# A change to a kernel

A Trainium2 kernel in raw Bass for eight cores. Each change is traced through the code before it is run; then its result is given, and at the end why.

## The inputs

From the reference program:

~~~python
D_MODEL = 1024
BATCH = 16
SEQ = 256
DEPTH = 2
DEC_BATCH = 4
DEC_SEQ = 1024
PAST_LEN = 512
GRID_W = 64
MIX_WIDTH = 1024
MLA_HEADS = 4
NOPE_DIM = 128
ROPE_DIM = 64
V_DIM = 128
QK_DIM = NOPE_DIM + ROPE_DIM
MLA_WIDTH = MLA_HEADS * V_DIM
Q_LORA = 384
KV_LORA = 256
POOL_GROUPS = 4
POOL_GROUP_DIM = 64
POOL_WIDTH = POOL_GROUPS * POOL_GROUP_DIM
POOL_WINDOWS = (2, 4, 8, 16)
CONV_WIDTH = 256
CONV_K = 3
IN_SPLITS = (Q_LORA, KV_LORA, ROPE_DIM, MLA_WIDTH, POOL_WIDTH, POOL_WIDTH,
             CONV_WIDTH, CONV_WIDTH, CONV_WIDTH, CONV_WIDTH)
IN_WIDTH = sum(IN_SPLITS)
ROPE_BASE = 10000.0
AXIS_DIM = ROPE_DIM // 2
Q_BLOCK = 128
ATTN_SCALE = QK_DIM ** -0.5
EPS = 1e-6
def setup_inputs(seed: int = 0) -> dict:
    key = jax.random.key(seed)
    ks = jax.random.split(key, 24)
    f32 = jnp.float32
    nrm = lambda k, s, sc: jax.random.normal(k, s, f32) * sc
    gain = lambda k, s: 1.0 + 0.1 * jax.random.normal(k, s, f32)
    return {
        "x_prompt": nrm(ks[0], (BATCH, SEQ, D_MODEL), 1.0),
        "x_sample": nrm(ks[1], (DEC_BATCH, DEC_SEQ, D_MODEL), 1.0),
        "cache_ckv": nrm(ks[2], (DEC_BATCH, DEPTH, PAST_LEN, KV_LORA), 1.0),
        "cache_krope": nrm(ks[3], (DEC_BATCH, DEPTH, PAST_LEN, ROPE_DIM), 1.0),
        "c": nrm(ks[4], (DEC_BATCH, D_MODEL), 1.0),
        "c_ctx": nrm(ks[5], (D_MODEL,), 1.0),
        "w_mod": nrm(ks[6], (DEPTH, D_MODEL, 3 * D_MODEL), 0.5 * D_MODEL ** -0.5),
        "b_mod": nrm(ks[7], (DEPTH, 3 * D_MODEL), 0.02),
        "g_norm": gain(ks[8], (DEPTH, D_MODEL)),
        "w_in": nrm(ks[9], (DEPTH, D_MODEL, IN_WIDTH), D_MODEL ** -0.5),
        "g_q": gain(ks[10], (DEPTH, Q_LORA)),
        "w_uq": nrm(ks[11], (DEPTH, Q_LORA, MLA_HEADS * QK_DIM), Q_LORA ** -0.5),
        "g_kv": gain(ks[12], (DEPTH, KV_LORA)),
        "w_ukv": nrm(ks[13], (DEPTH, KV_LORA, MLA_HEADS * (NOPE_DIM + V_DIM)), KV_LORA ** -0.5),
        "pool_w": nrm(ks[14], (DEPTH, POOL_GROUPS, POOL_GROUP_DIM, POOL_GROUP_DIM), POOL_GROUP_DIM ** -0.5),
        "pool_s": gain(ks[15], (DEPTH, POOL_WIDTH)),
        "conv_w": nrm(ks[16], (DEPTH, CONV_K, CONV_WIDTH), CONV_K ** -0.5),
        "w_out": nrm(ks[17], (DEPTH, MIX_WIDTH, D_MODEL), MIX_WIDTH ** -0.5),
        "g_final": gain(ks[18], (D_MODEL,)),
    }
~~~

## The kernel

This version passes the check below. Parts that the changes do not touch are left out, as marked.

~~~python
import contextlib
import numpy as np
import concourse.bass as bass
import concourse.mybir as mybir
from concourse.bass_utils import run_bass_kernel_spmd
F32 = mybir.dt.float32
BF = mybir.dt.bfloat16
AF = mybir.ActivationFunctionType
ALU = mybir.AluOpType
D = 1024
T = 1024
NKEY = 1536
DEPTH = 2
IN_W = 2816
ATTN_SCALE = 192 ** -0.5
EPS = 1e-6
BIG = 1.0e30
NU = 32
WIN_LOADS = [
    (0, 512, [("cq", 0, 0), ("cq", 1, 128), ("cq", 2, 256), ("ckv", 0, 384)]),
    (512, 512, [("ckv", 1, 512), ("kr", 0, 640), ("gm", 0, 768), ("gm", 1, 896)]),
    (1024, 512, [("gm", 2, 1024), ("gm", 3, 1152), ("px", 0, 1280)]),
# ... lines 23 to 26 left out
CHUNK = {(kind, idx): (li, col - c0, w) for li, (c0, w, chunks) in enumerate(WIN_LOADS) for kind, idx, col in chunks}
CONST_A = ("cvec", "b_modT", "g_normT")
CONST_B = ("g_qT", "g_kvT", "pool_sT", "conv_wT", "g_finalT", "convfix")
RING_ORDER = {0: (1, 2, 0), 1: (0, 1, 2)}
GATE_ROW = {"gm": 0, "gp": 4, "gc": 6}
W_CONV, W_SQ, W_PX, W_CKV, W_KR, W_RS, W_ROPE, W_ALL = 0, 3088, 5648, 6672, 8720, 9744, 11792, 12816
def win_slot(l, li):
    return RING_ORDER[l][li % 3]
def wout_slot(l, ob):
    return RING_ORDER[l][ob]
def mod_pieces(l):
    if l == 0:
        return [(0, j) for j in range(16, 24)] + [(1, j) for j in range(8)]
    return [(1, j) for j in range(16, 24)]
def all_pieces():
    return [p for l in range(DEPTH) for p in mod_pieces(l)]
OPENING = [("cq", 0, 0), ("cq", 0, 1), ("cq", 1, 0), ("cq", 1, 1), ("cq", 2, 0), ("cq", 2, 1), ("ckv", 0, 0)]
def stage_steps(l):
    if l == 0:
        steps = [("win",) + tile for tile in OPENING]
        steps += [("win",) + tile for tile in (("ckv", 0, 1), ("ckv", 1, 0), ("ckv", 1, 1), ("kr", 0, 0), ("kr", 0, 1))]
    else:
        steps = [("win", "cq", 0, 0), ("xst", 1), ("win", "cq", 1, 0), ("xn", 1)]
        steps += [("win", kind, idx, 0) for kind, idx in (("cq", 2), ("ckv", 0), ("ckv", 1), ("kr", 0))]
        steps += [("win", kind, idx, 1) for kind, idx in (("cq", 0), ("cq", 1), ("cq", 2), ("ckv", 0), ("ckv", 1), ("kr", 0))]
    steps += [("win", "gm", 0, 0), ("win", "gm", 0, 1), ("nq", 0), ("nq", 1), ("nkv", 0), ("nkv", 1), ("norms",)]
    for idx in (1, 2, 3):
        steps += [("win", "gm", idx, 0), ("win", "gm", idx, 1), ("kn", idx - 1, 0)]
    steps += [("px", jp) for jp in range(4)] + [("kn", 3, 0)]
    prep = []
    for i in range(16):
        h, half = i // 4, i // 2 % 2
        prep.append(("qn" if i % 2 == 0 else "qr", h, half))
        if i % 2 == 1:
            prep.append(("kn", i // 4, 1 + i // 2 % 2))
        if i % 4 == 3:
            prep.append(("pool", 0, i // 4))
    conv = []
    n = 0
    for li in (3, 4, 5):
        for kind, idx, _ in WIN_LOADS[li][2]:
            for half in range(2):
                if kind == "cc" and idx == 1 and half == 0:
                    steps += conv
                    conv = []
                steps.append(("win", kind, idx, half))
                if kind == "cb" and half == 1:
                    conv += [("conv", idx, k) for k in range(7)]
                for _ in range(1 + n % 2):
                    if prep:
                        steps.append(prep.pop(0))
                    if conv:
                        steps.append(conv.pop(0))
                n += 1
    late = [("pooly", 0, 0), ("pooly", 0, 1)] + [("pool", 1, g) for g in range(4)] + [("pooly", 1, 0), ("pooly", 1, 1)]
    late = prep + late
    for kt in range(12):
        steps.append(("v", kt))
        if conv:
            steps.append(conv.pop(0))
        if late and kt > 0:
            steps.append(late.pop(0))
    steps += late + conv
    pieces = mod_pieces(l)
    out, n, due = [], 0, 0
    for s in steps:
        out.append(s)
        if s[0] in ("win", "px"):
            n += 1
            if n > (26 if l == 0 else 16):
                due += 6 if l == 0 else 3
            if due >= 8 and pieces:
                due -= 8
                out.append(("mod",) + pieces.pop(0))
    return out + [("mod",) + p for p in pieces]
def unit(u):
    return u // 16, u // 4 % 4, (u // 16) * 4 + u % 4
def pool_terms(j, g):
    terms = [(j, (0 if j == 0 else 4 if j == 7 else 8 if j % 2 == 0 else 12) + g)]
    if j > 0:
        terms.append((j - 1, (24 if (j - 1) in (1, 3, 5) else 16) + g))
    if j < 7:
        terms.append((j + 1, (28 if j in (1, 3, 5) else 20) + g))
    return terms
class Marks:
    def __init__(self, known, sems):
        self.known, self.sems = known, sems
        self.made, self.count, self.passed = {}, {}, {}
    def sig(self, sem, *names, by=1):
        self.count[sem] = self.count.get(sem, 0) + by
        for n in names:
            self.made[n] = (sem, self.count[sem])
        return self.sems[sem] if self.known else self.sems["any"]
    def at(self, eng, *names):
        if not self.known:
            return [(self.sems["any"], 1)]
        best = {}
        for n in names:
            if n is not None:
                sem, v = self.known[n]
                best[sem] = max(best.get(sem, 0), v)
        out = []
        for sem, v in best.items():
            if self.passed.get((eng, sem), 0) < v:
                self.passed[(eng, sem)] = v
                out.append((self.sems[sem], v))
        return out
class Banks:
    def __init__(self):
        self.of, self.held, self.turn = {}, {}, 0
    def take(self, tile, n=8, bank=None):
        if bank is None:
            bank = self.turn % n
            self.turn += 1
        before = self.held.get(bank)
        self.held[bank] = tile
        self.of[tile] = bank
        return bank, (None if before is None else ("free", before))
def build_once(known, names):
    nc = bass.Bass("TRN2", target_bir_lowering=False)
    dr = {}
    def din(name, shape):
        dr[name] = nc.dram_tensor(name, list(shape), F32, kind="ExternalInput").ap()
    def dout(name, shape):
        dr[name] = nc.dram_tensor(name, list(shape), F32, kind="ExternalOutput").ap()
# ... lines 152 to 160 left out
    with contextlib.ExitStack() as stack:
        def sb(name, shape, dt):
            return stack.enter_context(nc.sbuf_tensor(name, list(shape), dt))
# ... lines 164 to 198 left out
        vtok = hT[:, :, :].rearrange("p a b -> p (a b)")[:, 0:6144]
# ... lines 200 to 221 left out
        psS = [stack.enter_context(nc.psum_tensor("psS%d" % i, [128, 1536], F32)) for i in range(2)]
        psO = [stack.enter_context(nc.psum_tensor("psO%d" % i, [128, 512], F32)) for i in range(2)]
        psG = [psS[i][:, c * 512:(c + 1) * 512] for i in range(2) for c in range(3)] + [psO[0][:, :], psO[1][:, :]]
        sems = {n: stack.enter_context(nc.semaphore("s_" + n)) for n in names}
        m = Marks(known, sems)
        sig, at = m.sig, m.at
        banks = Banks()
        def hsl(half):
            return slice(half * 512, (half + 1) * 512)
        block = stack.enter_context(nc.Block())
        @block.tensor
        def _(e):
            def stat(tile, aps, made, n=8):
                b, free = banks.take(tile, n)
                for s, v in at("pe", free, "ones"):
                    e.wait_ge(s, v)
                for i, ap in enumerate(aps):
                    for s, v in at("pe", made[i]):
                        e.wait_ge(s, v)
                    ins = e.matmul(psG[b], ones[:, :], ap, start=(i == 0), stop=(i == len(aps) - 1))
                ins.then_inc(sig("pe_stat", tile), 1)
            def xstat(n, half):
                stat(("st", n, half), [sqx[half][:, c, :] for c in range(8)], [("sq", n, c, half) for c in range(8)])
            def first_stats():
                tiles = [("st", 0, half) for half in range(2)]
                frees = [banks.take(tiles[half], bank=half) for half in range(2)]
                for s, v in at("pe", "ones"):
                    e.wait_ge(s, v)
                for c in range(8):
                    for half in range(2):
                        for s, v in at("pe", ("sq", 0, c, half)):
                            e.wait_ge(s, v)
                        ins = e.matmul(psG[half], ones[:, :], sqx[half][:, c, :], start=(c == 0), stop=(c == 7))
                        if c == 7:
                            ins.then_inc(sig("pe_stat", tiles[half]), 1)
            def first_mod(k):
                tile = ("mod2", k)
                b, free = banks.take(tile, bank=7)
                for s, v in at("pe", free, ("wmod", 0, k), ("wmod", 0, 8 + k), "scb"):
                    e.wait_ge(s, v)
                for part in range(2):
                    for kk in range(8):
                        ins = e.matmul(psG[b][:, part:part + 1], mfirst[2 * k + part][:, kk * 128:(kk + 1) * 128],
                                       scb[:, kk:kk + 1], start=(kk == 0), stop=(kk == 7))
                ins.then_inc(sig("pe_mod", tile), 1)
            def opening():
                first_mod(0)
                first_mod(1)
                for k in range(8):
                    for i, (kind, idx, half) in enumerate(OPENING):
# ... lines 272 to 281 left out
                        if k == 7:
                            ins.then_inc(sig("pe_win", (kind, 0, idx, half), ("win used", 0, li)), 1)
                    if k + 2 < 8:
                        first_mod(k + 2)
                banks.turn = 7
            def late_pieces():
                b, free = banks.take(("late",))
                for s, v in at("pe", free, "scb"):
                    e.wait_ge(s, v)
                for i in range(8):
                    for s, v in at("pe", ("wmod", 1, 8 + i)):
                        e.wait_ge(s, v)
                    for k in range(8):
                        ins = e.matmul(psG[b][:, i:i + 1], mlate[i][:, k * 128:(k + 1) * 128], scb[:, k:k + 1],
                                       start=(k == 0), stop=(k == 7))
                ins.then_inc(sig("pe_mod", ("late",)), 1)
            def mod_piece(piece):
                tile = ("mod",) + piece
                b, free = banks.take(tile)
                slot = mslot[all_pieces().index(piece) % 3]
                for s, v in at("pe", free, ("wmod",) + piece, "scb"):
                    e.wait_ge(s, v)
                for k in range(8):
                    ins = e.matmul(psG[b][:, 0:1], slot[:, k * 128:(k + 1) * 128], scb[:, k:k + 1],
                                   start=(k == 0), stop=(k == 7))
                ins.then_inc(sig("pe_mod", tile), 1)
            def win(l, kind, idx, half):
                li, off, w = CHUNK[kind, idx]
                slot = ring[win_slot(l, li)]
                b, free = banks.take((kind, l, idx, half))
                for s, v in at("pe", free, ("win", l, li)):
                    e.wait_ge(s, v)
                for k in range(8):
                    for s, v in at("pe", ("h", l, k, half)):
                        e.wait_ge(s, v)
                    ins = e.matmul(psG[b], slot[:, k * w + off:k * w + off + 128], hT[:, k, hsl(half)],
                                   start=(k == 0), stop=(k == 7))
                ins.then_inc(sig("pe_win", (kind, l, idx, half), ("win used", l, li)), 1)
            def px(l, jp):
                li, off, w = CHUNK["px", 0]
                slot = ring[win_slot(l, li)]
                b, free = banks.take(("px", l, jp))
                for s, v in at("pe", free, ("win", l, li)):
                    e.wait_ge(s, v)
                for jj in range(2):
                    j = jp * 2 + jj
                    for k in range(8):
                        ins = e.matmul(psG[b][:, jj * 256:(jj + 1) * 256], hT[:, k, j * 128:(j + 1) * 128],
                                       slot[:, k * w + off:k * w + off + 256], start=(k == 0), stop=(k == 7))
                ins.then_inc(sig("pe_win", ("px", l, jp), ("win used", l, li)), 1)
            def small_tile(l, tile):
                kind, name = tile[0], (tile[0], l) + tile[1:]
                b, free = banks.take(name)
                for s, v in at("pe", free):
                    e.wait_ge(s, v)
                if kind == "v":
                    kt = tile[1]
                    for k in range(2):
                        for s, v in at("pe", ("wkv", l), ("ctxc", l) if kt < 4 else ("ckvall", l, k)):
                            e.wait_ge(s, v)
                        ins = e.matmul(psG[b], ckvall[:, k, kt * 128:(kt + 1) * 128], wkv[:, k, 512:1024],
                                       start=(k == 0), stop=(k == 1))
                elif kind == "pool":
                    _, jh, g = tile
                    for s, v in at("pe", "poolconst", ("px out", l, 2 if jh == 0 else 3)):
                        e.wait_ge(s, v)
                    for jj in range(4):
                        j = jh * 4 + jj
                        terms = pool_terms(j, g)
                        for ti, (i, blk) in enumerate(terms):
                            ins = e.matmul(psG[b][0:64, jj * 128:(jj + 1) * 128],
                                           pxtok[:, i * 256 + g * 64:i * 256 + g * 64 + 64], poolA[:, blk, :],
                                           start=(ti == 0), stop=(ti == len(terms) - 1))
                elif kind == "pooly":
                    _, half, c = tile
                    for gg in range(2):
                        g = 2 * c + gg
                        for s, v in at("pe", ("pooled", l, half, g)):
                            e.wait_ge(s, v)
                        ins = e.matmul(psG[b], pwpad[l][64:128, g, :], pooledT[:, g, :], start=(gg == 0), stop=(gg == 1))
                elif kind == "kn":
                    _, h, kb = tile
                    for k in range(2):
                        for s, v in at("pe", ("wkv", l), ("ctxc", l) if kb == 0 else ("ckvall", l, k)):
                            e.wait_ge(s, v)
                        ins = e.matmul(psG[b], wkv[:, k, h * 128:(h + 1) * 128], ckvall[:, k, kb * 512:(kb + 1) * 512],
                                       start=(k == 0), stop=(k == 1))
                else:
                    _, h, half = tile
                    c0 = h * 128 if kind == "qn" else 512 + h * 128
                    for k in range(3):
                        for s, v in at("pe", ("wq", l), ("cqn", l, k)):
                            e.wait_ge(s, v)
                        ins = e.matmul(psG[b], wq[:, k, c0:c0 + 128], sqs[:, k, hsl(half)], start=(k == 0), stop=(k == 2))
                ins.then_inc(sig("pe_small", name), 1)
# ... lines 377 to 397 left out
            def scores(l, u):
                _, h, t = unit(u)
                for c in range(3):
                    b, free = banks.take(("S", l, u, c), bank=3 * (u % 2) + c)
                    for s, v in at("pe", free, ("kn out", l, h, c), ("qn out", l, h, t // 4)):
                        e.wait_ge(s, v)
                    e.matmul(psG[b], qnT[h][:, t * 128:(t + 1) * 128], knT[h][:, c * 512:(c + 1) * 512],
                             start=True, stop=False)
                    for s, v in at("pe", ("ctxk", l) if c == 0 else ("kr bf", l, c - 1), "poolconst",
                                   ("qr out", l, h, t // 4)):
                        e.wait_ge(s, v)
                    ins = e.matmul(psG[b], qrT[h][0:68, t * 128:(t + 1) * 128], krall[0:68, c * 512:(c + 1) * 512],
                                   start=False, stop=True)
                ins.then_inc(sig("pe_s", ("S", l, u)), 1)
            def spread(l, p):
                b, free = banks.take(("O", l, p), bank=6 + p % 2)
                for s, v in at("pe", free, ("rlo", l, p), "poolconst"):
                    e.wait_ge(s, v)
                for t in range(2):
                    c = (2 * p + t) % 4
                    out = psG[b][:, 256 + t * 128:256 + (t + 1) * 128]
                    e.matmul(out, rhi[:, c:c + 1].broadcast_to([128, 128]), ident[:, :], start=True, stop=False)
                    ins = e.matmul(out, rlo[:, c:c + 1].broadcast_to([128, 128]), ident[:, :], start=False, stop=True)
                ins.then_inc(sig("pe_r", ("R", l, p)), 1)
            def values(l, p):
                _, h, _ = unit(2 * p)
                for kt in range(12):
                    for s, v in at("pe", ("v out", l, kt), ("PT", l, 2 * p), ("PT", l, 2 * p + 1), ("recT", l, p)):
                        e.wait_ge(s, v)
                    ins = e.matmul(psG[6 + p % 2][:, 0:256], vtok[:, kt * 512 + h * 128:kt * 512 + (h + 1) * 128],
                                   probT[p % 3][:, kt, :], start=(kt == 0), stop=(kt == 11))
                ins.then_inc(sig("pe_o", ("Ofull", l, p)), 1)
            def wout(l, half, oc, n):
                ob, mm = oc // 4, oc % 4
                slot = ring[wout_slot(l, ob)]
                b, free = banks.take(("wo", l, oc, half), n)
                for s, v in at("pe", free, ("wout", l, ob)):
                    e.wait_ge(s, v)
                for k in range(8):
                    for s, v in at("pe", ("mix", l, k, half)):
                        e.wait_ge(s, v)
                    ins = e.matmul(psG[b], slot[:, k * 512 + mm * 128:k * 512 + (mm + 1) * 128], mixT[:, k, hsl(half)],
                                   start=(k == 0), stop=(k == 7))
                ins.then_inc(sig("pe_out", ("wo", l, oc, half)), 1)
            def attention(l):
                for s in range(NU):
                    scores(l, s)
                    if s >= 6 and s % 2 == 0:
                        values(l, (s - 6) // 2)
                    if s >= 5 and s % 2 == 1:
                        spread(l, (s - 5) // 2)
                wout(l, 0, 0, 6)
                values(l, 13)
                spread(l, 14)
                wout(l, 0, 1, 6)
                wout(l, 0, 2, 6)
                values(l, 14)
                spread(l, 15)
                wout(l, 0, 3, 6)
                wout(l, 0, 4, 6)
                wout(l, 0, 5, 6)
                values(l, 15)
                wout(l, 0, 6, 6)
                wout(l, 0, 7, 6)
                for oc in range(8):
                    wout(l, 1, oc, 8)
                    if oc == 1 and l + 1 < DEPTH:
                        late_pieces()
                    if oc == 2:
                        xstat(l + 1, 0)
# ... lines 468 to 474 left out
        def _(e):
            def rstd(tile, half, nfeat, out, name, free=None):
                b = banks.of[tile]
                for s, v in at("act", tile, "eps", free):
                    e.wait_ge(s, v)
                e.activation(out=out[:, hsl(half)], in_=psG[b], func=AF.Ln, scale=1.0 / nfeat,
                             bias=epsT[:, 0:1]).then_inc(sig("a_rs", ("free", tile), ("ln", name, half)), 1)
                for s, v in at("act", ("ln", name, half)):
                    e.wait_ge(s, v)
                e.activation(out=out[:, hsl(half)], in_=out[:, hsl(half)], func=AF.Exp,
                             scale=-0.5).then_inc(sig("a_rs", ("rs", name, half)), 1)
            def square(n, c, half):
                for s, v in at("act", ("x", c) if n == 0 else ("res", n - 1, c, half),
                               None if n == 0 else ("PT", n - 1, NU - 1) if half == 0 else ("wo", n - 1, 7, 0)):
                    e.wait_ge(s, v)
                e.activation(out=sqx[half][:, c, :], in_=xT[:, c, hsl(half)],
                             func=AF.Square).then_inc(sig("a_sq", ("sq", n, c, half)), 1)
            def gain(c):
                for s, v in at("act", ("sq", DEPTH, c, 1)):
                    e.wait_ge(s, v)
                e.activation(out=xT[:, c, hsl(1)], in_=xT[:, c, hsl(1)], func=AF.Identity,
                             scale=small["g_finalT"][:, c:c + 1]).then_inc(sig("a_gain", ("gain", c)), 1)
            def modulate(l, c, half):
                for s, v in at("act", ("xn", l, c, half), ("gs", l), ("modT", l, c), ("Ofull", l - 1, 15),
                               ("PT", l - 1, 29)):
                    e.wait_ge(s, v)
                e.activation(out=hT[:, c, hsl(half)], in_=xnb[c % 4], func=AF.Identity, scale=gs[:, l, c:c + 1],
                             bias=modT[:, l, c:c + 1]).then_inc(sig("a_h", ("h", l, c, half)), 1)
            def stage(l):
                for step in stage_steps(l):
                    if step[0] == "win":
                        _, kind, idx, half = step
                        tile = (kind, l, idx, half)
                        if kind == "cq":
                            for s, v in at("act", ("cq out", l, idx, half), ("st", l, 0), ("PT", l - 1, NU - 1) if l else None):
                                e.wait_ge(s, v)
                            e.activation(out=sqs[:, idx, hsl(half)], in_=cqT[idx][:, hsl(half)],
                                         func=AF.Square).then_inc(sig("a_win", ("cqsq", l, idx, half)), 1)
                        elif kind == "ckv":
                            for s, v in at("act", ("ckv out", l, idx, half)):
                                e.wait_ge(s, v)
                            e.activation(out=sqs[:, 3 + idx, hsl(half)], in_=ckvT[:, idx, hsl(half)],
                                         func=AF.Square).then_inc(sig("a_win", ("ckvsq", l, idx, half)), 1)
                        elif kind in GATE_ROW:
                            row = GATE_ROW[kind] + idx
                            for s, v in at("act", tile, ("st", l, 1), ("wo", l - 1, 7, 1) if l else None):
                                e.wait_ge(s, v)
                            e.activation(out=mixT[:, row, hsl(half)], in_=psG[banks.of[tile]],
                                         func=AF.Silu).then_inc(sig("a_win", ("free", tile), ("gate", l, row, half)), 1)
                        elif kind == "cc":
                            for s, v in at("act", tile, ("cqn", l, 2), ("conv", l, 0) if idx else None):
                                e.wait_ge(s, v)
                            e.activation(out=acc[:, hsl(half)], in_=psG[banks.of[tile]],
                                         func=AF.Copy).then_inc(sig("a_win", ("free", tile), ("cc out", l, idx, half)), 1)
                    elif step[0] == "nq":
                        rstd(("nq", l, step[1]), step[1], 384, rs[1], ("q", l), ("Ofull", l - 1, 14) if l else None)
                    elif step[0] == "nkv":
                        rstd(("nkv", l, step[1]), step[1], 256, rs[0], ("kv", l), ("xn", l, 7, 1))
                    elif step[0] == "kn":
                        _, h, kb = step
                        name = ("kn", l, h, kb)
                        for s, v in at("act", name, ("S", l - 1, NU - 1) if l else None):
                            e.wait_ge(s, v)
                        e.activation(out=knT[h][:, kb * 512:(kb + 1) * 512], in_=psG[banks.of[name]],
                                     func=AF.Copy).then_inc(sig("a_kn", ("free", name), ("kn out", l, h, kb)), 1)
                    elif step[0] == "v" and step[1] % 2 == 1:
                        kt = step[1]
                        name = ("v", l, kt)
                        for s, v in at("act", name, ("win used", l, 5)):
                            e.wait_ge(s, v)
                        e.activation(out=vtok[:, kt * 512:(kt + 1) * 512], in_=psG[banks.of[name]],
                                     func=AF.Copy).then_inc(sig("a_v", ("free", name), ("v out", l, kt)), 1)
            def exps(l, u):
                for s, v in at("act", ("Sc", l, u), ("PT", l, u - 5) if u > 4 else ("win used", l, 5),
                               ("rec", l, (u - 4) // 2) if u > 3 else ("rec", l - 1, 15) if l else None,
                               ("pool", l, 1, 3), ("qr", l, 3, 1), ("st", l, 0)):
                    e.wait_ge(s, v)
                e.activation(out=prob[u % 5], in_=ssb[u % 2], func=AF.Exp, scale=-1.0, bias=lowest[:, u % 4:u % 4 + 1],
                             accum_out=sums[:, u % 4:u % 4 + 1]).then_inc(sig("a_exp", ("exp", l, u)), 1)
            def reciprocals(l, p):
                for s, v in at("act", ("R", l, p), ("gateR", l, p - 2) if p > 1 else ("qr out", l, 3, 1)):
                    e.wait_ge(s, v)
                e.activation(out=recT[p % 2], in_=psG[6 + p % 2][:, 256:512],
                             func=AF.Copy).then_inc(sig("a_r", ("recT", l, p)), 1)
            def attention(l):
                for u in range(NU):
                    exps(l, u)
                    if u >= 3 and u % 2 == 1 and u < NU - 1:
                        reciprocals(l, (u - 3) // 2)
                reciprocals(l, 14)
                for c in range(2):
                    square(l + 1, c, 0)
                reciprocals(l, 15)
                for c in range(2, 8):
                    square(l + 1, c, 0)
                rstd(("st", l + 1, 0), 0, D, rs[0], ("x", l + 1), ("Ofull", l, 14))
                for c in range(8):
                    square(l + 1, c, 1)
                    if l + 1 < DEPTH and c > 3:
                        modulate(l + 1, 2 * c - 8, 0)
                        modulate(l + 1, 2 * c - 7, 0)
                    if l + 1 == DEPTH and c < 7:
                        gain(c)
                rstd(("st", l + 1, 1), 1, D, rs[0], ("x", l + 1))
                if l + 1 < DEPTH:
                    for c in range(8):
                        modulate(l + 1, c, 1)
            for s, v in at("act", "const A"):
                e.wait_ge(s, v)
            e.activation(out=scb[:], in_=small["cvec"][:], func=AF.Silu).then_inc(sig("a_scb", "scb"), 1)
            for s, v in at("act", "eps"):
                e.wait_ge(s, v)
            e.activation(out=warm[:], in_=epsT[:], func=AF.Ln).then_inc(sig("a_scb"), 1)
            for c in range(8):
                square(0, c, 0)
# ... lines 590 to 600 left out
        def _(e):
            roped = []
            def first_mod(k):
                name = ("mod2", k)
                for s, v in at("dve", name, "const A"):
                    e.wait_ge(s, v)
                e.tensor_tensor(out=modT[:, 0, k:16:8], in0=psG[7][:, 0:2], in1=small["b_modT"][:, 0, k:16:8],
                                op=ALU.add).then_inc(sig("d_mod", ("free", name), ("modT", 0, k)), 1)
                for s, v in at("dve", ("modT", 0, k)):
                    e.wait_ge(s, v)
                e.scalar_tensor_tensor(out=gs[:, 0, k:k + 1], in0=modT[:, 0, 8 + k:9 + k], scalar=1.0,
                                       in1=small["g_normT"][:, 0, k:k + 1], op0=ALU.add,
                                       op1=ALU.mult).then_inc(sig("d_mod", ("gs", 0, k)), 1)
            def late_pieces():
                for s, v in at("dve", ("late",)):
                    e.wait_ge(s, v)
                e.tensor_tensor(out=modT[:, 1, 8:16], in0=psG[banks.of["late",]][:, 0:8], in1=small["b_modT"][:, 1, 8:16],
                                op=ALU.add).then_inc(sig("d_mod", ("free", ("late",)), ("modT", 1, 15)), 1)
                scales(1)
            def mod_piece(piece):
                l, j = piece
                name = ("mod", l, j)
                for s, v in at("dve", name):
                    e.wait_ge(s, v)
                e.tensor_tensor(out=modT[:, l, j:j + 1], in0=psG[banks.of[name]][:, 0:1], in1=small["b_modT"][:, l, j:j + 1],
                                op=ALU.add).then_inc(sig("d_mod", ("free", name), ("modT", l, j)), 1)
            def scales(l):
                for s, v in at("dve", ("modT", l, 15)):
                    e.wait_ge(s, v)
                e.scalar_tensor_tensor(out=gs[:, l, :], in0=modT[:, l, 8:16], scalar=1.0, in1=small["g_normT"][:, l, :],
                                       op0=ALU.add, op1=ALU.mult).then_inc(sig("d_mod", ("gs", l)), 1)
# ... lines 632 to 643 left out
            def win(l, kind, idx, half):
# ... lines 645 to 650 left out
                if kind == "cq":
                    for s, v in at("dve", ("exp", l - 1, NU - 1) if l else None):
                        e.wait_ge(s, v)
                    e.tensor_copy(out=cqT[idx][:, hsl(half)], in_=ps).then_inc(
                        sig("d_win", ("free", tile), ("cq out", l, idx, half)), 1)
                elif kind == "ckv":
                    for s, v in at("dve", ("h", l, 7, 1) if l else None):
                        e.wait_ge(s, v)
                    e.tensor_copy(out=ckvT[:, idx, hsl(half)], in_=ps).then_inc(
                        sig("d_win", ("free", tile), ("ckv out", l, idx, half)), 1)
                elif kind == "kr":
# ... lines 662 to 668 left out
                elif kind == "cb":
                    for s, v in at("dve", ("cqn", l, 2), ("conv", l, 0) if idx else None):
                        e.wait_ge(s, v)
                    e.tensor_copy(out=cbT[:, hsl(half)], in_=ps).then_inc(
                        sig("d_win", ("free", tile), ("cb out", l, idx, half)), 1)
                elif kind == "ch":
# ... lines 675 to 678 left out
            def norms(l):
# ... lines 680 to 691 left out
                for i in range(2):
# ... lines 693 to 699 left out
                    e.tensor_copy(out=ckvall[:, i, 512:NKEY], in_=ckvT[:, i, :]).then_inc(
                        sig("d_norm", ("ckvall", l, i)), 1)
            def conv(l, i, k):
                cw = small["conv_wT"]
                done = ("conv", l, i)
                for s, v in at("dve", done + (k - 1,) if k else ("z", l, i, 1), "nwb"):
                    e.wait_ge(s, v)
# ... lines 707 to 715 left out
                                                 op0=ALU.mult, op1=ALU.add)
                elif k == 3:
                    ins = e.scalar_tensor_tensor(out=acc[:, 256:1024:256], in0=zT[:, 256:1024:256],
                                                 scalar=nwb[:, l, i, 0:1], in1=acc[:, 256:1024:256], op0=ALU.mult,
                                                 op1=ALU.add)
                else:
                    ins = e.scalar_tensor_tensor(out=acc[:, 255:1023:256], in0=zT[:, 257:1025:256],
                                                 scalar=nwb[:, l, i, 1:2], in1=acc[:, 255:1023:256], op0=ALU.mult,
                                                 op1=ALU.add)
                ins.then_inc(sig("d_conv", done + (k,)), 1)
            def small_tile(l, tile):
                kind, name = tile[0], (tile[0], l) + tile[1:]
                if kind == "kn" or (kind == "v" and tile[1] % 2 == 1):
                    return
                ps = psG[banks.of[name]]
                for s, v in at("dve", name):
                    e.wait_ge(s, v)
                if kind == "v":
                    kt = tile[1]
                    for s, v in at("dve", ("win used", l, 5)):
                        e.wait_ge(s, v)
                    e.tensor_copy(out=vtok[:, kt * 512:(kt + 1) * 512], in_=ps).then_inc(
                        sig("d_small", ("free", name), ("v out", l, kt)), 1)
                elif kind == "pool":
                    _, jh, g = tile
                    for s, v in at("dve", ("pooly", l, 0, g // 2) if jh else ("Ofull", l - 1, 15) if l else None):
                        e.wait_ge(s, v)
                    e.tensor_copy(out=pooledT[:, g, :], in_=ps[0:64, :]).then_inc(
                        sig("d_small", ("free", name), ("pooled", l, jh, g)), 1)
                elif kind == "pooly":
                    _, half, c = tile
                    for s, v in at("dve", ("gate", l, 4 + c, half)):
                        e.wait_ge(s, v)
                    e.scalar_tensor_tensor(out=mixT[:, 4 + c, hsl(half)], in0=ps, scalar=small["pool_sT"][:, l, c:c + 1],
                                           in1=mixT[:, 4 + c, hsl(half)], op0=ALU.mult, op1=ALU.mult).then_inc(
                        sig("d_small", ("free", name), ("mix", l, 4 + c, half)), 1)
                elif kind == "qn":
                    _, h, half = tile
                    for s, v in at("dve", ("S", l - 1, NU - 1) if l else None):
                        e.wait_ge(s, v)
                    e.tensor_copy(out=qnT[h][:, hsl(half)], in_=ps).then_inc(
                        sig("d_small", ("free", name), ("qn out", l, h, half)), 1)
                else:
                    _, h, half = tile
                    for s, v in at("dve", ("S", l - 1, NU - 1) if l else None):
                        e.wait_ge(s, v)
                    rope(name, half, qrT[h][0:64, hsl(half)], ("qr out", l, h, half))
            def xn(l, c, half):
                for s, v in at("dve", ("rs", ("x", l), half), ("Ofull", l - 1, 15),
                               ("h", l, c - 4, half) if c > 3 else ("h", l, c + 4, 0) if half else None):
                    e.wait_ge(s, v)
                e.tensor_tensor(out=xnb[c % 4], in0=xT[:, c, hsl(half)], in1=rs[0][:, hsl(half)],
                                op=ALU.mult).then_inc(sig("d_xn", ("xn", l, c, half)), 1)
            def stage(l):
                for step in stage_steps(l):
                    if step[0] == "win":
                        win(l, *step[1:])
                    elif step[0] == "px":
# ... lines 774 to 776 left out
                        e.tensor_copy(out=pxtok[:, jp * 512:(jp + 1) * 512],
                                      in_=psG[banks.of[("px", l, jp)]]).then_inc(
                            sig("d_win", ("free", ("px", l, jp)), ("px out", l, jp)), 1)
                    elif step[0] == "xn":
                        for c in range(8):
                            xn(l, c, 1)
                    elif step[0] == "norms":
                        norms(l)
                    elif step[0] == "conv" and step[2] < 5:
                        conv(l, *step[1:])
                    elif step[0] == "mod":
                        mod_piece(step[1:])
                    elif step[0] in ("v", "pool", "pooly", "kn", "qn", "qr"):
                        small_tile(l, step)
            def scores_out(l, u):
                for s, v in at("dve", ("S", l, u), ("exp", l, u - 2) if u > 1 else ("conv", l, 1),
                               ("conv", l, 0)):
                    e.wait_ge(s, v)
                e.tensor_scalar(out=ssb[u % 2], in0=psS[u % 2][:, :], scalar1=1.0, scalar2=None, op0=ALU.mult,
                                op1=ALU.min, accum_out=lowest[:, u % 4:u % 4 + 1]).then_inc(
                    sig("d_sc", ("Sc", l, u), *[("free", ("S", l, u, c)) for c in range(3)]), 1)
            def reciprocal(l, p):
                c = (2 * p) % 4
                for s, v in at("dve", ("exp", l, 2 * p + 1), ("rlo", l, p - 2) if p > 1 else ("rlo", l - 1, p + 14) if l else None):
                    e.wait_ge(s, v)
                e.reciprocal(out=rec[:, c:c + 2], in_=sums[:, c:c + 2]).then_inc(sig("d_rec", ("rec", l, p)), 1)
            def finish(l, p):
                half, h, t = unit(2 * p)
                cols = slice(t * 128, t * 128 + 256)
                made = [("mix", l, h, half)] if p % 2 else []
                for s, v in at("dve", ("Ofull", l, p), ("gateR", l, p)):
                    e.wait_ge(s, v)
                e.tensor_tensor(out=mixT[:, h, cols], in0=psG[6 + p % 2][:, 0:256], in1=gateR[p % 2],
                                op=ALU.mult).then_inc(sig("d_fin", ("free", ("O", l, p)), *made), 1)
            def residual(l, half, oc):
                name = ("wo", l, oc, half)
                for s, v in at("dve", name, ("modT", l, 16 + oc)):
                    e.wait_ge(s, v)
                e.scalar_tensor_tensor(out=xT[:, oc, hsl(half)], in0=psG[banks.of[name]],
                                       scalar=modT[:, l, 16 + oc:17 + oc], in1=xT[:, oc, hsl(half)],
                                       op0=ALU.mult, op1=ALU.add).then_inc(
                    sig("d_res", ("free", name), ("res", l, oc, half)), 1)
            def final(c, half):
                for s, v in at("dve", ("rs", ("x", DEPTH), half), ("sq", DEPTH, c, half)):
                    e.wait_ge(s, v)
                e.scalar_tensor_tensor(out=xT[:, c, hsl(half)], in0=xT[:, c, hsl(half)],
                                       scalar=small["g_finalT"][:, c:c + 1], in1=rs[0][:, hsl(half)], op0=ALU.mult,
                                       op1=ALU.mult).then_inc(sig("d_y", ("y", c, half)), 1)
            def attention(l):
                for u in range(NU):
                    scores_out(l, u)
                    if u > 2 and u % 2 == 1:
                        reciprocal(l, (u - 3) // 2)
                    if u >= 6 and u % 2 == 0:
                        finish(l, (u - 6) // 2)
                reciprocal(l, 15)
                residual(l, 0, 0)
                finish(l, 13)
                residual(l, 0, 1)
                residual(l, 0, 2)
                finish(l, 14)
                for oc in (3, 4, 5):
                    residual(l, 0, oc)
                finish(l, 15)
                residual(l, 0, 6)
                residual(l, 0, 7)
                for oc in range(8):
                    residual(l, 1, oc)
                    if oc == 1 and l + 1 < DEPTH:
                        late_pieces()
                    if oc > 3:
                        for c in (2 * oc - 8, 2 * oc - 7):
                            if l + 1 < DEPTH:
                                xn(l + 1, c, 0)
                            else:
                                final(c, 0)
# ... lines 853 to 893 left out
        def _(e):
            pieces = all_pieces()
            def first_mod(k):
                for part in range(2):
                    e.dma_start(out=mfirst[2 * k + part], in_=dr["w_mod"][0, 8 * part + k]).then_inc(
                        sig("mfirst%d" % k, ("wmod", 0, 8 * part + k), by=16), 16)
            def late_pieces(a, b):
                for s, v in at("pool", ("exp", 0, NU - 1), ("mod",) + pieces[15]):
                    e.wait_ge(s, v)
                for i in range(a, b):
                    e.dma_start(out=mlate[i], in_=dr["w_mod"][1, 8 + i]).then_inc(
                        sig("mlate%d" % i, ("wmod", 1, 8 + i), by=16), 16)
            def load_piece(i):
                if i >= len(pieces):
                    return
                l, j = pieces[i]
                for s, v in at("pool", ("mod",) + pieces[i - 3] if i > 2 else None, ("late",) if l > 0 and j > 15 else None):
                    e.wait_ge(s, v)
                e.dma_start(out=mslot[i % 3][:, :], in_=dr["w_mod"][l, j]).then_inc(
                    sig("mslot%d" % (i % 3), ("wmod", l, j), by=16), 16)
            def load_win(l, li, before):
                c0, w, _ = WIN_LOADS[li]
                slot = win_slot(l, li)
                for s, v in at("pool", before):
                    e.wait_ge(s, v)
                e.dma_start(out=ring[slot][:, 0:8 * w], in_=dr["w_in"][l][:, 8 * c0:8 * (c0 + w)]).then_inc(
                    sig("ring%d" % slot, ("win", l, li), by=16), 16)
            def load_wout(l, ob):
                slot = wout_slot(l, ob)
                for s, v in at("pool", ("win used", l, 3 + ob)):
                    e.wait_ge(s, v)
                e.dma_start(out=ring[slot][:, :], in_=dr["w_out"][l, ob]).then_inc(
                    sig("ring%d" % slot, ("wout", l, ob), by=16), 16)
            def load_kv(l):
                for s, v in at("pool", ("v", l - 1, 11) if l else None):
                    e.wait_ge(s, v)
                e.dma_start(out=wkv[:, :, :].rearrange("p k n -> p (k n)"), in_=dr["w_ukv"][l]).then_inc(
                    sig("wkv", ("wkv", l), by=16), 16)
                for k in range(2):
                    e.dma_start(out=ckvall[:, k, 0:512], in_=dr["ctx_ckvT"][l, k * 128:(k + 1) * 128, :]).then_inc(
                        sig("ctxc%d" % l, ("ctxc", l), by=16), 16)
            def load_q(l):
                for s, v in at("pool", ("qr", l - 1, 3, 1) if l else None):
                    e.wait_ge(s, v)
                e.dma_start(out=wq[:, :, :].rearrange("p k n -> p (k n)"), in_=dr["w_uq"][l]).then_inc(
                    sig("wq", ("wq", l), by=16), 16)
            def load_kr(l):
                for s, v in at("pool", ("S", l - 1, NU - 1) if l else None):
                    e.wait_ge(s, v)
                e.dma_start(out=krall[0:64, 0:512], in_=dr["ctx_krT"][l, :, :]).then_inc(
                    sig("ctxk%d" % l, ("ctxk", l), by=16), 16)
# ... lines 945 to 956 left out
            def split(l, p):
                c = (2 * p) % 4
                for s, v in at("pool", ("rec", l, p), ("R", l, p - 2) if p > 1 else ("R", l - 1, p + 14) if l else None):
                    e.wait_ge(s, v)
                e.tensor_copy(out=rhi[:, c:c + 2], in_=rec[:, c:c + 2]).then_inc(sig("p_r", ("rhi", l, p)), 1)
                for s, v in at("pool", ("rhi", l, p)):
                    e.wait_ge(s, v)
                e.tensor_tensor(out=rlo[:, c:c + 2], in0=rec[:, c:c + 2], in1=rhi[:, c:c + 2],
                                op=ALU.subtract).then_inc(sig("p_r", ("rlo", l, p)), 1)
            def gates(l, p):
                half, h, t = unit(2 * p)
                for s, v in at("pool", ("recT", l, p), ("gate", l, h, half),
                               ("free", ("O", l, p - 2)) if p > 1 else ("qr out", l, 3, 1)):
                    e.wait_ge(s, v)
                e.tensor_tensor(out=gateR[p % 2], in0=recT[p % 2], in1=mixT[:, h, t * 128:t * 128 + 256],
                                op=ALU.mult).then_inc(sig("p_g", ("gateR", l, p)), 1)
            def conv_gates(l, i):
                for s, v in at("pool", ("conv", l, i, 4), ("cb out", l, i, 0), ("cb out", l, i, 1)):
                    e.wait_ge(s, v)
                e.tensor_tensor(out=acc, in0=acc, in1=cbT, op=ALU.mult).then_inc(sig("p_conv", ("conv", l, i, 5)), 1)
                for s, v in at("pool", ("conv", l, i, 5), ("gate", l, 6 + i, 0), ("gate", l, 6 + i, 1)):
                    e.wait_ge(s, v)
                e.tensor_tensor(out=mixT[:, 6 + i, :], in0=acc, in1=mixT[:, 6 + i, :], op=ALU.mult).then_inc(
                    sig("p_conv", ("conv", l, i), ("mix", l, 6 + i, 0), ("mix", l, 6 + i, 1)), 1)
# ... lines 981 to 1083 left out
def build_program():
    _, m = build_once({}, ["any"])
    nc, _ = build_once(dict(m.made), sorted(m.count))
    return nc
POOL_WINDOWS = (2, 4, 8, 16)
def _pool_blocks(seq_len):
    L = seq_len
    blocks = np.zeros((32, 128, 128), np.float32)
    for g, w in enumerate(POOL_WINDOWS):
        A = np.zeros((1024, 1024), np.float32)
# ... lines 1094 to 1108 left out
def _rope_tables(L, identity):
# ... lines 1110 to 1112 left out
    else:
        rows = L // 64
        row = np.repeat(np.arange(rows), 64).astype(np.float64)
        col = np.tile(np.arange(64), rows).astype(np.float64)
# ... lines 1117 to 1125 left out
def _win_columns():
    cut = lambda a, n: list(range(a, a + n))
    cols = cut(0, 704) + cut(672, 32) + cut(640, 32) + cut(704, 768) + cut(2496, 256)
    cols += cut(1984, 128) + cut(2240, 128) + cut(1728, 128) + cut(1472, 256)
    return cols + cut(2112, 128) + cut(2368, 128) + cut(1856, 128)
def _uq_columns():
    cols = [h * 192 + i for h in range(4) for i in range(128)]
    for h in range(4):
        r = h * 192 + 128
        cols += list(range(r, r + 64)) + list(range(r + 32, r + 64)) + list(range(r, r + 32))
    return cols
def _by_partition(w):
    n, rows, c = w.shape
    return np.ascontiguousarray(w.reshape(n, rows // 128, 128, c).transpose(0, 2, 1, 3).reshape(n, 128, -1))
_NC_CACHE = {}
def make_in_maps(x_prompt, x_sample, cache_ckv, cache_krope, c, c_ctx, w_mod, b_mod, g_norm, w_in,
# ... lines 1142 to 1146 left out
    def pvec(v):
        v = np.asarray(v)
        lead = v.shape[:-1]
        C = v.shape[-1] // 128
        return np.ascontiguousarray(np.moveaxis(v.reshape(lead + (C, 128)), -1, 0))
# ... lines 1152 to 1199 left out
def kernel(**inputs):
    in_maps = make_in_maps(**inputs)
    if "nc" not in _NC_CACHE:
        _NC_CACHE["nc"] = build_program()
    nc = _NC_CACHE["nc"]
    res = run_bass_kernel_spmd(nc, in_maps, core_ids=list(range(8)))
    return assemble(res.results)
# ... lines 1207 to 1223 left out
~~~

## The check

Each version is built for the chip and then run in the instruction-level simulator with its race detector on. The run must end, and the outputs must be finite and agree with the reference within bounds. A version can fail by a data race, a semaphore race, a deadlock, NaN or inf, wrong values, a read of memory that it has not written, or a refusal by the build. The simulator fills memory that was never written with NaN and refuses most reads of bytes that still belong to an earlier tile.

## Change 1, to the kernel above

~~~diff
--- before.py
+++ after.py
@@ -80,13 +80,11 @@
                 n += 1
     late = [("pooly", 0, 0), ("pooly", 0, 1)] + [("pool", 1, g) for g in range(4)] + [("pooly", 1, 0), ("pooly", 1, 1)]
     late = prep + late
-    for kt in range(12):
-        steps.append(("v", kt))
+    while late or conv:
         if conv:
             steps.append(conv.pop(0))
-        if late and kt > 0:
+        if late:
             steps.append(late.pop(0))
-    steps += late + conv
     pieces = mod_pieces(l)
     out, n, due = [], 0, 0
     for s in steps:
@@ -329,9 +327,9 @@
                         ins = e.matmul(psG[b][:, jj * 256:(jj + 1) * 256], hT[:, k, j * 128:(j + 1) * 128],
                                        slot[:, k * w + off:k * w + off + 256], start=(k == 0), stop=(k == 7))
                 ins.then_inc(sig("pe_win", ("px", l, jp), ("win used", l, li)), 1)
-            def small_tile(l, tile):
+            def small_tile(l, tile, bank=None):
                 kind, name = tile[0], (tile[0], l) + tile[1:]
-                b, free = banks.take(name)
+                b, free = banks.take(name, bank=bank)
                 for s, v in at("pe", free):
                     e.wait_ge(s, v)
                 if kind == "v":
@@ -442,6 +440,9 @@
             def attention(l):
                 for s in range(NU):
                     scores(l, s)
+                    if s < 4:
+                        for i in range(3):
+                            small_tile(l, ("v", 3 * s + i), bank=6 + i % 2)
                     if s >= 6 and s % 2 == 0:
                         values(l, (s - 6) // 2)
                     if s >= 5 and s % 2 == 1:
@@ -537,13 +538,12 @@
                             e.wait_ge(s, v)
                         e.activation(out=knT[h][:, kb * 512:(kb + 1) * 512], in_=psG[banks.of[name]],
                                      func=AF.Copy).then_inc(sig("a_kn", ("free", name), ("kn out", l, h, kb)), 1)
-                    elif step[0] == "v" and step[1] % 2 == 1:
-                        kt = step[1]
-                        name = ("v", l, kt)
-                        for s, v in at("act", name, ("win used", l, 5)):
-                            e.wait_ge(s, v)
-                        e.activation(out=vtok[:, kt * 512:(kt + 1) * 512], in_=psG[banks.of[name]],
-                                     func=AF.Copy).then_inc(sig("a_v", ("free", name), ("v out", l, kt)), 1)
+            def value(l, kt):
+                name = ("v", l, kt)
+                for s, v in at("act", name, ("win used", l, 5)):
+                    e.wait_ge(s, v)
+                e.activation(out=vtok[:, kt * 512:(kt + 1) * 512], in_=psG[banks.of[name]],
+                             func=AF.Copy).then_inc(sig("a_v", ("free", name), ("v out", l, kt)), 1)
             def exps(l, u):
                 for s, v in at("act", ("Sc", l, u), ("PT", l, u - 5) if u > 4 else ("win used", l, 5),
                                ("rec", l, (u - 4) // 2) if u > 3 else ("rec", l - 1, 15) if l else None,
@@ -558,6 +558,9 @@
                              func=AF.Copy).then_inc(sig("a_r", ("recT", l, p)), 1)
             def attention(l):
                 for u in range(NU):
+                    if u < 4:
+                        value(l, 3 * u)
+                        value(l, 3 * u + 2)
                     exps(l, u)
                     if u >= 3 and u % 2 == 1 and u < NU - 1:
                         reciprocals(l, (u - 3) // 2)
@@ -725,18 +728,12 @@
                 ins.then_inc(sig("d_conv", done + (k,)), 1)
             def small_tile(l, tile):
                 kind, name = tile[0], (tile[0], l) + tile[1:]
-                if kind == "kn" or (kind == "v" and tile[1] % 2 == 1):
+                if kind == "kn":
                     return
                 ps = psG[banks.of[name]]
                 for s, v in at("dve", name):
                     e.wait_ge(s, v)
-                if kind == "v":
-                    kt = tile[1]
-                    for s, v in at("dve", ("win used", l, 5)):
-                        e.wait_ge(s, v)
-                    e.tensor_copy(out=vtok[:, kt * 512:(kt + 1) * 512], in_=ps).then_inc(
-                        sig("d_small", ("free", name), ("v out", l, kt)), 1)
-                elif kind == "pool":
+                if kind == "pool":
                     _, jh, g = tile
                     for s, v in at("dve", ("pooly", l, 0, g // 2) if jh else ("Ofull", l - 1, 15) if l else None):
                         e.wait_ge(s, v)
@@ -788,6 +785,12 @@
                         mod_piece(step[1:])
                     elif step[0] in ("v", "pool", "pooly", "kn", "qn", "qr"):
                         small_tile(l, step)
+            def value(l, kt):
+                name = ("v", l, kt)
+                for s, v in at("dve", name, ("win used", l, 5)):
+                    e.wait_ge(s, v)
+                e.tensor_copy(out=vtok[:, kt * 512:(kt + 1) * 512], in_=psG[banks.of[name]]).then_inc(
+                    sig("d_small", ("free", name), ("v out", l, kt)), 1)
             def scores_out(l, u):
                 for s, v in at("dve", ("S", l, u), ("exp", l, u - 2) if u > 1 else ("conv", l, 1),
                                ("conv", l, 0)):
@@ -825,6 +828,8 @@
             def attention(l):
                 for u in range(NU):
                     scores_out(l, u)
+                    if u < 4:
+                        value(l, 3 * u + 1)
                     if u > 2 and u % 2 == 1:
                         reciprocal(l, (u - 3) // 2)
                     if u >= 6 and u % 2 == 0:
~~~

### Trace

1. The hunks in order.
 - `stage_steps`: the twelve `("v", kt)` steps go, and the leftover `conv` and `late` steps alternate.
 - PE `small_tile`: takes an optional `bank`.
 - PE `attention`: for s = 0..3, three v tiles after `scores(l, s)`, in `bank=6 + i % 2`.
 - ACT: the odd-kt copy leaves `stage`. A new `value` (sem `a_v`) runs for 3u and 3u+2 before `exps(l, u)`, u < 4.
 - DVE: the even-kt copy leaves `small_tile`. A new `value` (sem `d_small`) runs for 3u+1 after `scores_out(l, u)`.
 - Buffers: `vtok` (a view of `hT`), `wkv`, `ckvall`, `psO`.

2. Coverage.
 - PE makes kt = 3s+i, so 0..11 once each.
 - ACT copies 0,2,3,5,6,8,9,11 and DVE copies 1,4,7,10, so every tile has one evacuator.
 - The names are unchanged: `("v", l, kt)`, its `free`, and `("v out", l, kt)`.
 - `values` first runs at s = 6, after all twelve, and waits `("v out", l, kt)` for each kt.

3. Banks by hand.
 - s=0: kt0→6, kt1→7, kt2→6. s=1: kt3→6, kt4→7, kt5→6. s=3: kt9→6, kt10→7, kt11→6.
 - `take(name, bank=bank)` returns the previous holder. kt0 waits for the last stage tile in bank 6, kt2 for kt0, kt3 for kt2, kt4 for kt1.
 - `spread(l, 0)` at s=5 takes bank 6 and waits `("free", ("v", l, 11))`. `spread(l, 1)` takes bank 7 and waits for kt10.
 - Scores use banks 0..5. ACT reads only bank 6 among v tiles and DVE only bank 7, so the two engines do not meet PE or each other in a bank without a wait.
 - The Trainium skill's PSUM page makes such a meeting an error; these waits order every reuse.

4. Accumulation. Each v tile is `start=(k == 0), stop=(k == 1)` on a whole bank, with nothing between its two matmuls on PE. That `start` clears bits of its own bank only, by the PSUM page. `spread` and `values` later begin with `start=True`, so leftover v data in bank 6 is overwritten.

5. Could the new interleaving deadlock?
 - PE: S0, v0, v1, v2, S1, v3, v4, v5, S2, ... ACT: v0, v2, exp0, v3, v5, exp1, ... DVE: Sc0, v1, Sc1, v4, Sc2, ...
 - v2 needs ACT's copy of v0, which needs only v0 and `("win used", l, 5)`.
 - v3 needs the copy of v2, which precedes exp0.
 - v4 needs DVE's copy of v1, after Sc0; Sc0 needs S0 and the convs.
 - v5 needs ACT's copy of v3, after exp0; exp0 needs Sc0.
 - S2 needs Sc0. Sc2 needs exp0. S3 needs Sc1.
 - v9 needs the copy of v8, ahead of exp2. v10 needs the copy of v7, after Sc2. v11 needs the copy of v9, ahead of exp3 but after exp2; exp2 needs Sc2, hence S2 and exp0.
 - Every edge points backwards. `exps` asks for `rec` of its own layer only from u=4, when `reciprocal(l, 0)` at DVE u=3 follows Sc3 and exp1. No cycle forms here.

6. Does GpSimd close a cycle?
 - `load_kv(1)` waits `("v", 0, 11)`, which now follows S3 and hence Sc1, which needs `("conv", 0, 1)` from `conv_gates`.
 - If `load_kv(1)` stood before `conv_gates(0, 1)` in that queue, the two would lock.
 - The queue's main order is in the omitted lines 981 to 1083, so it is not visible and nothing is assumed.
 - If the load stands after the stage's gates, v11 needs no further GpSimd work: exps 0..2 of layer 0 ask for no `split` or `gates`.

7. Is `hT` overwritten while still read? `vtok` covers its first 6144 columns per partition. Both `value` functions keep `("win used", l, 5)`, and PE issues its layer matmuls in order with matmuls completing in program order, as the TensorE page states. The final increment for load 5 therefore covers the earlier reads of `hT`. On the far side, `modulate(l+1, ...)` waits `("Ofull", l, 15)`, after the last `vtok` read.

8. Are `wkv` and `ckvall` still intact when v reads them later?
 - `load_kv(l+1)` is gated by `("v", l, 11)`, which moves with the tile, and the last `kn` precedes it on PE.
 - `norms(l+1)` rewrites `ckvall` columns 512 up, on DVE, after layer l's attention; residuals there wait on `wo`, later on PE than every v.
 - Could an attention buffer share these bytes, since S no longer implies v done? The allocations are omitted. `wkv` and the context part of `ckvall` are refilled with only v11 as their printed gate, which does not fit sharing with live attention buffers. The remainder is not shown.

9. Dropped waits.
 - ACT used to wait v11 and DVE v10 before attention. `exps` still names `("pool", l, 1, 3)`, `("qr", l, 3, 1)` and `("win used", l, 5)`. `scores_out` names S and both convs.
 - `Marks.at` drops a `pe_small` wait after ACT has passed v0, whose count exceeds that of pool (1, 3); PE alone raises `pe_small`, so the elision holds.
 - `a_v` is raised by ACT alone and `d_small` by DVE alone, in emission order, and `build_once` recomputes the counts.

10. The reordered leftovers.
 - `late` keeps its order: prep, `pooly 0`, `pool 1`, `pooly 1`. DVE's `pool` with jh=1 waits `("pooly", l, 0, g // 2)`, earlier on PE.
 - `conv` keeps k order, and the loop drains both lists.
 - Mod steps are placed by counts of `win` and `px`, so they do not move against those.

11. Rotation. `turn` falls by 12 per layer: 0 modulo 6, 4 modulo 8. `wout` with n=6 keeps its banks. With n=8, a half-1 tile may meet banks 6 or 7 at another oc and waits `("free", ("O", l, 14))` or `("O", l, 15)`; `finish(14)` and `finish(15)` precede every half-1 residual on DVE and depend on values issued earlier on PE. `late_pieces` and `xstat` take the returned `free` as well.

12. Legality. ACT and DVE copy PSUM to SBUF with the shapes used before, [128, 512] to `vtok`. GpSimd gets no PSUM operand, and no storage is added.

13. Forecast. No fault follows from the printed lines. The riskiest access is the v tiles' use of banks 6 and 7 beside scores and the first `spread`; `b, free = banks.take(name, bank=bank)` with the wait on `free` closes it. The remaining doubt is the unseen GpSimd order around `load_kv(1)` and the unseen buffer aliases. The version should pass.

Verdict before the run: it passes the check (chance of passing: 83 in 100).

### Result

The version passed the check. It also gave the right result on a Trainium2 chip.

## Why change 1 passed

A near version deadlocked:

~~~text
DeadlockException: Deadlock detected!
simulate(): machine quiescent with 5 timeline(s) still parked — deadlock:
  Core 0: ACT waits for PE, PE waits for ACT.
  Core 0: ACT is stuck at I-3627 (EventSemaphore, just before kernel.py:557): s_pe_r (Sem162) is 0 and must be >= 1. PE I-1151 (Matmult, kernel.py:418) would add 1, but comes 11 instructions after I-1140, where PE is stuck; 31 more instructions would add to it.
  Core 0: PE is stuck at I-1140 (EventSemaphore, just before kernel.py:340): s_a_v (Sem108) is 4 and must be >= 5. ACT I-3631 (Activation, kernel.py:545) would add 1, but comes 4 instructions after I-3627, where ACT is stuck; 7 more instructions would add to it.
[cut]
~~~

From that version to this one:

~~~diff
--- before.py
+++ after.py
@@ -441,7 +441,7 @@
                 for s in range(NU):
                     scores(l, s)
-                    if s < 6:
-                        for kt in (2 * s, 2 * s + 1):
-                            small_tile(l, ("v", kt), bank=6 + kt % 2)
+                    if s < 4:
+                        for i in range(3):
+                            small_tile(l, ("v", 3 * s + i), bank=6 + i % 2)
                     if s >= 6 and s % 2 == 0:
                         values(l, (s - 6) // 2)
@@ -559,6 +559,7 @@
             def attention(l):
                 for u in range(NU):
-                    if u < 6:
-                        value(l, 2 * u)
+                    if u < 4:
+                        value(l, 3 * u)
+                        value(l, 3 * u + 2)
                     exps(l, u)
                     if u >= 3 and u % 2 == 1 and u < NU - 1:
@@ -828,6 +829,6 @@
                 for u in range(NU):
                     scores_out(l, u)
-                    if u < 6:
-                        value(l, 2 * u + 1)
+                    if u < 4:
+                        value(l, 3 * u + 1)
                     if u > 2 and u % 2 == 1:
                         reciprocal(l, (u - 3) // 2)
~~~

The easiest place to break is the loop between ACT and PE through bank 6. On ACT, `reciprocals(l, 0)` runs at u = 3 and waits for `("R", l, 0)`. PE produces that in `spread(l, 0)` at s = 5, in bank 6. Any v tile that PE must issue before that spread, and any bank-6 copy the spread waits for, must therefore not depend on an ACT copy queued after `reciprocals(l, 0)`.

`if s < 4:` on PE and `if u < 4:` on ACT keep this. The last ACT copy, `value(l, 11)`, stands before `exps(l, 3)`, hence before `reciprocals(l, 0)`. It frees bank 6 for the spread, and PE has no v tile left at s = 5.

In the near version, `if s < 6:` put tiles 10 and 11 at s = 5, ahead of `spread(l, 0)`. Tile 10 in bank 6 needed the copy of tile 8, which ACT reached only at u = 4, after `reciprocals(l, 0)`. The message shows it: PE needs `s_a_v` at 5 with 4 present (tiles 0, 2, 4, 6), while ACT needs `s_pe_r` at 1 with 0 present. The tile numbers follow from these counts and the loops in the diff; the cycle itself is printed. The rule, each engine's in-order queue plus the bank's `free` wait, comes from the code and message.

The trace in hindsight. Steps 3 and 5 decided it, but incompletely. Step 3 found that `spread(l, 0)` waits for `("free", ("v", l, 11))`; step 5 ordered the v tiles against the `exps`. Neither followed `reciprocals(l, 0)` at u = 3 back to that spread, the edge that closed the near version's cycle, so "No cycle forms here" was right without its riskiest edge being traced. Steps 6 and 8 rested on left-out lines, the GpSimd queue order and the buffer allocations. The pass shows that `load_kv(1)` closes no cycle and that the simulator found no race on aliased buffers. The right result on the chip was reported separately.

To carry over. When tiles move into a loop that already has lagged steps on two engines, check that each bank's copy sits in its engine's queue before any step waiting for a result that the other engine issues only after needing that copy.
